# A change to a kernel

A Trainium2 kernel in raw Bass for eight cores. Each change is traced through the code before it is run; then its result is given, and at the end why.

## The reference

~~~python
import jax, jax.numpy as jnp
from jax import lax
import numpy as np
D_MODEL = 1024
BATCH = 8
SEQ = 4096
DEPTH = 2
N_EVEN = (DEPTH + 1) // 2
N_ODD = DEPTH // 2
EPS = 1e-6
A_WIDTH = D_MODEL // 2
CONV_WIDTH = 3
B_WIDTH = D_MODEL // 2
HG_HEADS = 4
HG_DK = B_WIDTH // HG_HEADS
HG_DV = B_WIDTH // HG_HEADS
HG_CHUNK = 64
IN0_SIZES = (A_WIDTH, A_WIDTH, A_WIDTH, B_WIDTH, B_WIDTH, B_WIDTH, B_WIDTH)
IN0_COLS = sum(IN0_SIZES)
IN0_SPLITS = tuple(int(s) for s in np.cumsum(IN0_SIZES)[:-1])
GM_WIDTH = D_MODEL
GM_GROUPS = 4
GM_CHUNK = 128
D_FF = 4 * D_MODEL
kernel_name = "hybrid_conv_hgrn2_gmlp_adaln"
def rmsnorm(x, g):
    xf = x.astype(jnp.float32)
    inv = lax.rsqrt(jnp.mean(xf * xf, axis=-1, keepdims=True) + EPS)
    return (xf * inv).astype(x.dtype) * g
def layernorm(x, g, b):
    xf = x.astype(jnp.float32)
    mu = jnp.mean(xf, axis=-1, keepdims=True)
    xc = xf - mu
    inv = lax.rsqrt(jnp.mean(xc * xc, axis=-1, keepdims=True) + EPS)
    return (xc * inv).astype(x.dtype) * g + b
def ada_modulation(c, w, b):
    m = jnp.einsum('bd,de->be', jax.nn.silu(c), w) + b
    return jnp.split(m[:, None, :], 6, axis=-1)
def short_conv_mixer(gate_b, gate_c, h, w_conv, b_conv):
    z = gate_c * h
    s = z.shape[1]
    zp = jnp.pad(z, ((0, 0), (CONV_WIDTH - 1, 0), (0, 0)))
    conv = b_conv
    for tap in range(CONV_WIDTH):
        conv = conv + zp[:, tap:tap + s, :] * w_conv[tap]
    return gate_b * conv
def hgrn2_mixer(q, f_logit, i, g, lower_bound, gain):
    f32 = jnp.float32
    bsz, s, _ = q.shape
    n_chunks = s // HG_CHUNK
    lb = lower_bound.astype(f32)
    f = lb + (1.0 - lb) * jax.nn.sigmoid(f_logit.astype(f32))
    log_f = jnp.log(f)
    k = 1.0 - f
    def to_chunks(t, d):
        return t.reshape(bsz, n_chunks, HG_CHUNK, HG_HEADS, d).transpose(1, 0, 3, 2, 4)
    qc = to_chunks(q.astype(f32), HG_DK)
    kc = to_chunks(k, HG_DK)
    lfc = to_chunks(log_f, HG_DK)
    vc = to_chunks(i.astype(f32), HG_DV)
    causal = jnp.tril(jnp.ones((HG_CHUNK, HG_CHUNK), dtype=bool))[:, :, None]
    def step(state, inp):
        qb, kb, lfb, vb = inp
        cum = jnp.cumsum(lfb, axis=2)
        o_inter = jnp.einsum('bhck,bhkv->bhcv', qb * jnp.exp(cum), state)
        diff = cum[:, :, :, None, :] - cum[:, :, None, :, :]
        decay = jnp.exp(jnp.where(causal, diff, -jnp.inf))
        scores = jnp.einsum('bhtk,bhtsk,bhsk->bhts', qb, decay, kb)
        o_intra = jnp.einsum('bhts,bhsv->bhtv', scores, vb)
        last = cum[:, :, -1:, :]
        k_dec = kb * jnp.exp(last - cum)
        new_state = (jnp.exp(last[:, :, 0, :])[..., None] * state
                     + jnp.einsum('bhck,bhcv->bhkv', k_dec, vb))
        return new_state, o_inter + o_intra
    s0 = jnp.zeros((bsz, HG_HEADS, HG_DK, HG_DV), f32)
    _, o = lax.scan(step, s0, (qc, kc, lfc, vc))
    o = o.transpose(1, 0, 3, 2, 4).reshape(bsz, s, HG_HEADS, HG_DV)
    o = o * lax.rsqrt(jnp.mean(o * o, axis=-1, keepdims=True) + EPS)
    o = o.reshape(bsz, s, HG_HEADS * HG_DV) * gain.astype(f32) * jax.nn.silu(g.astype(f32))
    return o.astype(q.dtype)
def spatial_gating_mixer(z, ln_g, ln_b, w_s, b_s):
    u, v = jnp.split(z, 2, axis=-1)
    v = layernorm(v, ln_g, ln_b)
    bsz, s, e = v.shape
    vc = v.reshape(bsz, s // GM_CHUNK, GM_CHUNK, GM_GROUPS, e // GM_GROUPS)
    mask = jnp.tril(jnp.ones((GM_CHUNK, GM_CHUNK), dtype=w_s.dtype))
    w = w_s * mask
    mixed = jnp.einsum('gts,bnsgd->bntgd', w, vc) + b_s.T[None, None, :, :, None]
    return u * mixed.reshape(bsz, s, e)
def setup_inputs(seed: int = 0) -> dict:
    key = jax.random.key(seed)
    ks = jax.random.split(key, 24)
    nrm = jax.random.normal
    D = D_MODEL
    inp = {}
    inp["x"] = nrm(ks[0], (BATCH, SEQ, D), jnp.float32)
    inp["c"] = nrm(ks[1], (BATCH, D), jnp.float32)
    inp["ada_w"] = nrm(ks[2], (DEPTH, D, 6 * D), jnp.float32) * D ** -0.5
    inp["ada_b"] = nrm(ks[3], (DEPTH, 6 * D), jnp.float32) * 0.02
    inp["norm_mix_g"] = 1.0 + 0.02 * nrm(ks[4], (DEPTH, D), jnp.float32)
    inp["norm_ffn_g"] = 1.0 + 0.02 * nrm(ks[5], (DEPTH, D), jnp.float32)
    inp["w_in0"] = nrm(ks[6], (N_EVEN, D, IN0_COLS), jnp.float32) * D ** -0.5
    inp["conv_w"] = nrm(ks[7], (N_EVEN, CONV_WIDTH, A_WIDTH), jnp.float32) * CONV_WIDTH ** -0.5
    inp["conv_b"] = 0.02 * nrm(ks[8], (N_EVEN, A_WIDTH), jnp.float32)
    inp["hg_lb"] = 0.5 * nrm(ks[9], (DEPTH + 1, B_WIDTH), jnp.float32)
    inp["hg_gain"] = 1.0 + 0.02 * nrm(ks[10], (N_EVEN, B_WIDTH), jnp.float32)
    inp["w_out0"] = nrm(ks[11], (N_EVEN, A_WIDTH + B_WIDTH, D), jnp.float32) * (A_WIDTH + B_WIDTH) ** -0.5
    inp["w_in1"] = nrm(ks[12], (N_ODD, D, 2 * GM_WIDTH), jnp.float32) * D ** -0.5
    inp["b_in1"] = 0.02 * nrm(ks[13], (N_ODD, 2 * GM_WIDTH), jnp.float32)
    inp["gm_ln_g"] = 1.0 + 0.02 * nrm(ks[14], (N_ODD, GM_WIDTH), jnp.float32)
    inp["gm_ln_b"] = 0.02 * nrm(ks[15], (N_ODD, GM_WIDTH), jnp.float32)
    inp["gm_ws"] = nrm(ks[16], (N_ODD, GM_GROUPS, GM_CHUNK, GM_CHUNK), jnp.float32) * GM_CHUNK ** -0.5
    inp["gm_bs"] = 1.0 + 0.02 * nrm(ks[17], (N_ODD, GM_GROUPS, GM_CHUNK), jnp.float32)
    inp["w_out1"] = nrm(ks[18], (N_ODD, GM_WIDTH, D), jnp.float32) * GM_WIDTH ** -0.5
    inp["w_ff1"] = nrm(ks[19], (DEPTH, D, D_FF), jnp.float32) * D ** -0.5
    inp["w_ff2"] = nrm(ks[20], (DEPTH, D_FF, D), jnp.float32) * D_FF ** -0.5
    inp["final_g"] = 1.0 + 0.02 * nrm(ks[21], (D,), jnp.float32)
    return inp
def reference(x, c, ada_w, ada_b, norm_mix_g, norm_ffn_g, w_in0, conv_w, conv_b,
              hg_lb, hg_gain, w_out0, w_in1, b_in1, gm_ln_g, gm_ln_b, gm_ws, gm_bs,
              w_out1, w_ff1, w_ff2, final_g):
    lower_bounds = jnp.cumsum(jax.nn.softmax(hg_lb.astype(jnp.float32), axis=0), axis=0)
    for layer in range(DEPTH):
        sh1, sc1, g1, sh2, sc2, g2 = ada_modulation(c, ada_w[layer], ada_b[layer])
        h = rmsnorm(x, norm_mix_g[layer]) * (1.0 + sc1) + sh1
        j = layer // 2
        if layer % 2 == 0:
            p = jnp.einsum('bsd,de->bse', h, w_in0[j])
            a_b, a_c, a_h, b_q, b_f, b_i, b_g = jnp.split(p, IN0_SPLITS, axis=-1)
            y_a = short_conv_mixer(a_b, a_c, a_h, conv_w[j], conv_b[j])
            y_b = hgrn2_mixer(b_q, b_f, b_i, b_g, lower_bounds[layer], hg_gain[j])
            y = jnp.einsum('bse,ed->bsd', jnp.concatenate([y_a, y_b], axis=-1), w_out0[j])
        else:
            z = jax.nn.gelu(jnp.einsum('bsd,de->bse', h, w_in1[j]) + b_in1[j])
            y = spatial_gating_mixer(z, gm_ln_g[j], gm_ln_b[j], gm_ws[j], gm_bs[j])
            y = jnp.einsum('bse,ed->bsd', y, w_out1[j])
        x = x + g1 * y
        h = rmsnorm(x, norm_ffn_g[layer]) * (1.0 + sc2) + sh2
        hid = jnp.square(jax.nn.relu(jnp.einsum('bsd,df->bsf', h, w_ff1[layer])))
        x = x + g2 * jnp.einsum('bsf,fd->bsd', hid, w_ff2[layer])
    return rmsnorm(x, final_g)
~~~

## The kernel

This version passes the check below. Parts that the changes do not touch are left out, as marked.

~~~python
import contextlib
import numpy as np
import concourse.bass as bass
import concourse.mybir as mybir
from concourse.bass_utils import run_bass_kernel_spmd
F32 = mybir.dt.float32
BF16 = mybir.dt.bfloat16
AF = mybir.ActivationFunctionType
ALU = mybir.AluOpType
D = 1024
S = 4096
TT = 512
NT = S // TT
# ... lines 14 to 26 left out
V_LNB = 192
# ... lines 28 to 52 left out
class DSem:
    __slots__ = ("h", "count", "last", "i")
    def __init__(self, handle, i):
# ... lines 56 to 58 left out
        self.last = None
# ... lines 60 to 64 left out
class Prog:
# ... lines 66 to 77 left out
    def dsem(self):
        n = len(self.dsems)
        if n == len(self.handles):
            self.handles.append(self.stack.enter_context(self.nc.semaphore("d%d" % n)))
        d = DSem(self.handles[n], n)
        self.dsems.append(d)
        return d
    def bank(self):
# ... lines 86 to 91 left out
        self.banks.append(b)
        return b
    def buf(self, name, lo, size):
        b = Buf(name, lo, lo + size)
        for o in self.ranged:
            if o.lo < b.hi and b.lo < o.hi:
                b.over.append(o)
                o.over.append(b)
        self.ranged.append(b)
        return b
    def op(self, q, fn, reads=(), writes=(), cost=0.1, dsem=None, table=None, nbytes=0, after=()):
# ... lines 103 to 105 left out
        preds = set(a.i for a in after if a is not None)
        for b in reads:
            assert b.w is not None or b.lo < 0, b.name
            if b.w is not None:
                preds.add(b.w)
            for x in b.over:
                if x.w is not None:
                    preds.add(x.w)
        for b in writes:
            if b.w is not None:
                preds.add(b.w)
            preds.update(b.r)
            for x in b.over:
                if x.w is not None:
                    preds.add(x.w)
                preds.update(x.r)
        if dsem is not None:
            if dsem.last is not None:
                preds.add(dsem.last)
            dsem.last = o.i
# ... lines 126 to 133 left out
        for b in reads:
            if b.w != o.i:
                b.r.append(o.i)
# ... lines 137 to 142 left out
        o.take = []
        o.holds = set(b.hold for b in list(reads) + list(writes) if b.hold is not None)
        for n in sorted(o.holds):
            if not self.banks[n].users:
                o.take.append(n)
            self.banks[n].users.append(o.i)
        for p in o.preds:
            self.ops[p].succs.append(o.i)
        self.ops.append(o)
# ... lines 152 to 154 left out
    def schedule(self):
# ... lines 156 to 168 left out
        for o in ops:
            if o.npred == 0:
                future[o.q].append((0.0, o.key, o.i))
        left = len(ops)
        while left:
            best = None
            for q in ENGINES:
                if avail[q]:
                    t = free[q]
                elif future[q]:
# ... lines 179 to 209 left out
            if q == "act" and o.table is not None and o.table != table:
                table = o.table
                order[q].append(("table", table))
# ... lines 213 to 222 left out
            for n in o.holds:
                busers[n] -= 1
                b = where[n]
                blast[b].append(o.i)
# ... lines 227 to 229 left out
            order[q].append(("op", o))
            glob.append(o)
            left -= 1
            for s_ in o.succs:
                x = ops[s_]
                x.npred -= 1
                if x.npred == 0:
# ... lines 237 to 242 left out
                    future[x.q].append((r, x.key, x.i))
# ... lines 244 to 246 left out
    def place_waits(self, glob, order):
# ... lines 248 to 252 left out
        for n, o in enumerate(glob):
# ... lines 254 to 256 left out
            for p in sorted(o.preds, key=lambda p: -pos[p]):
# ... lines 258 to 263 left out
                w.append((s, v))
# ... lines 265 to 278 left out
        for q in ENGINES:
            lst = []
            for kind, x in order[q]:
                if kind == "table":
                    lst.append(("t", x))
# ... lines 284 to 287 left out
                for s, v in best.items():
                    lst.append(("w", self.handle(s), v))
                if x.dsem is None:
                    lst.append(("o", x.fn, self.sem[q], 1))
                else:
                    lst.append(("o", x.fn, x.dsem.h, 16))
            self.q[q] = lst
        for q in ENGINES:
            if count[q]:
                self.q["sp"].append(("w", self.sem[q], count[q]))
        for d in self.dsems:
            if d.count:
                self.q["sp"].append(("w", d.h, d.count))
    def handle(self, s):
        return self.sem[s[1]] if s[0] == "q" else self.dsems[s[1]].h
    def emit(self, qn, eng):
        for th in self.q[qn]:
            if th[0] == "w":
                eng.wait_ge(th[1], th[2])
            elif th[0] == "t":
# ... lines 308 to 310 left out
SLOT = 8192
AR = 51680 * 4
KB = 1024
def build_program(ntiles=NT):
# ... lines 315 to 330 left out
    with contextlib.ExitStack() as stack:
# ... lines 332 to 345 left out
        ps = stack.enter_context(nc.psum_tensor("ps", [128, 8, 512], F32))
# ... lines 347 to 350 left out
        def record(P):
# ... lines 352 to 355 left out
            b_consts, b_vcol, b_small, b_sil, b_lb = Buf("consts"), Buf("vcol"), Buf("small"), Buf("sil"), Buf("lb")
            b_mod = [[Buf("mod%d_%d" % (l, g)) for g in range(6)] for l in range(2)]
            b_s1 = [[Buf("s1_%d_%d" % (l, w)) for w in range(2)] for l in range(2)]
            xsb = [[Buf("xs%d_%d" % (t, c)) for c in range(8)] for t in range(NT)]
            def view(off, shape, dtype):
# ... lines 361 to 371 left out
                elif len(shape) == 4:
                    v = v.rearrange("p (a b c) -> p a b c", b=shape[2], c=shape[3])
                return v, sz
            class Region:
                def __init__(self, start, end=AR):
                    self.o = int(start)
                    self.end = int(end)
                def take(self, name, shape, dtype, nbuf=1):
                    v, sz = view(self.o, shape, dtype)
                    sz = (sz + 31) // 32 * 32
                    per = sz // nbuf
                    bufs = [P.buf("%s%d" % (name, i), self.o + i * per, per) for i in range(nbuf)]
                    self.o += sz
                    assert self.o <= self.end, (name, self.o, self.end)
                    return v, bufs
# ... lines 387 to 396 left out
            def stt(out, in0, scalar, in1, op0, op1, reads, writes, cost=0.75):
                return P.op("dve", lambda e: e.scalar_tensor_tensor(out=out, in0=in0, scalar=scalar, in1=in1, op0=op0,
                                                                    op1=op1), reads, writes, cost)
# ... lines 400 to 405 left out
            def dma(q, out, in_, reads, writes, ds, nbytes, after=()):
                return P.op(q, lambda e: e.dma_start(out=out, in_=in_), reads, writes, 0.4, dsem=ds, nbytes=nbytes,
                            after=after)
# ... lines 409 to 412 left out
            def group8(bk, lhs, rhs, reads, n=8, start=True, stop=True, cost=1.73):
                pairs = [(lhs(k), rhs(k)) for k in range(n)]
                def f(e):
                    ins = None
                    for k, (a, b) in enumerate(pairs):
                        ins = mm(e, ps[:, bk, :], a, b, start and k == 0, stop and k == n - 1)
# ... lines 419 to 425 left out
            def vc(base, i):
                return vcol[:, base + i:base + i + 1]
            wslot = [P.buf("wslot%d" % k, k * SLOT, SLOT) for k in range(16)]
            wds = [P.dsem() for _ in range(16)]
            wlast = []
            def pool_dma(out, in_, reads, writes, ds, nbytes):
                o = dma("pool", out, in_, reads, writes, ds, nbytes, after=[wlast[-4]] if len(wlast) >= 4 else [])
                wlast.append(o)
# ... lines 434 to 444 left out
            RS = Region(196 * 1024)
# ... lines 446 to 452 left out
            for t in range(2):
                bk = next_main()
                P.op("pe", lambda e, t=t, bk=bk: e.transpose(out=ps[:, bk, 0:128], in_=vrow[:, t, :], identity=ident),
                     [b_vrow, b_consts], [bank[bk]], 0.3)
                P.op("dve", lambda e, t=t, bk=bk: e.tensor_copy(out=vcol[:, t * 128:(t + 1) * 128], in_=ps[:, bk, 0:128]),
                     [bank[bk]], [b_vcol], 0.3)
            act(siluc[:], vcol[:, V_C:V_C + 8], AF.Silu, [b_vcol], [b_sil], 0.25, T_SILU)
            act(etmp[:, 0:12], vcol[:, V_HGLB:V_HGLB + 12], AF.Exp, [b_vcol], [b_lb], 0.25, T_EXP)
            tt(etmp[:, 12:16], etmp[:, 0:4], etmp[:, 4:8], ALU.add, [b_lb], [b_lb], 0.1)
            tt(etmp[:, 12:16], etmp[:, 12:16], etmp[:, 8:12], ALU.add, [b_lb], [b_lb], 0.1)
            P.op("dve", lambda e: e.reciprocal(out=etmp[:, 12:16], in_=etmp[:, 12:16]), [b_lb], [b_lb], 0.1)
            tt(lbc[:, 0:4], etmp[:, 0:4], etmp[:, 12:16], ALU.mult, [b_lb], [b_lb], 0.1)
            ts(lbc[:, 4:8], lbc[:, 0:4], -0.5, 0.5, ALU.mult, ALU.add, [b_lb], [b_lb], 0.1)
            ts(lbc[:, 8:12], lbc[:, 0:4], 0.5, 0.5, ALU.mult, ALU.add, [b_lb], [b_lb], 0.1)
# ... lines 467 to 470 left out
            def ada_piece(l, pc, ap, b, ds):
# ... lines 472 to 474 left out
                def f(e):
                    ins = None
                    for es in range(2):
                        for kc in range(8):
                            ins = mm(e, ps[:, bk, es:es + 1], ap[:, kc, es * 128:(es + 1) * 128], siluc[:, kc:kc + 1],
# ... lines 480 to 484 left out
                tt(modc[:, col:col + 2], ps[:, bk, 0:2], vcol[:, V_ADAB + col:V_ADAB + col + 2], ALU.add,
                   [bank[bk], b_vcol], [b_mod[l][grp]], 0.15)
                if pc % 4 == 3 and grp in (1, 4):
# ... lines 488 to 490 left out
                    stt(s1c[:, o:o + 8], modc[:, l * 48 + grp * 8:l * 48 + grp * 8 + 8], 1.0, vcol[:, base:base + 8],
                        ALU.add, ALU.mult, [b_mod[l][grp], b_vcol], [b_s1[l][w]], 0.15)
            RM = Region(72 * KB, 144 * KB)
# ... lines 494 to 511 left out
            RM = Region(144 * KB, 160 * KB)
# ... lines 513 to 515 left out
            RM = Region(160 * KB, 176 * KB)
            xr, xrb = RM.take("xr", [128, 8, TT], F32, 8)
            RM = Region(176 * KB)
# ... lines 519 to 521 left out
            RM = Region(186.25 * KB)
# ... lines 523 to 533 left out
            xls = [P.dsem() for _ in range(8)]
            xss = [P.dsem() for _ in range(8)]
            nx = {}
            def x_load(ring, src, sbufs, c, t):
# ... lines 538 to 541 left out
                dma("sp", xr[:, s, :], src[c, :, t * TT:(t + 1) * TT], sbufs, [xrb[s]], xls[s], 1 << 18)
# ... lines 543 to 551 left out
            def norm_inv(bk, invB, b_inv):
                act(invB, ps[:, bk, :], AF.Ln, [bank[bk], b_small], [b_inv], 0.7, T_EXP, epsc[:, 0:1])
                act(invB, invB, AF.Exp, [b_inv], [b_inv], 0.6, T_EXP, scale=-0.5)
            def norm_b(l, which, t, src, sb_of, xr, xrb, h, hb, invB, b_inv, tmp, tmpb):
                sh = 0 if which == 0 else 3
                for c in range(8):
                    s = x_load((xr, xrb, 0), src, sb_of(t, c), c, t)
                    tb = c % 2
                    tt(tmp[:, tb, :], xr[:, s, :], invB, ALU.mult, [xrb[s], b_inv], [tmpb[tb]])
# ... lines 561 to 565 left out
            def m0_norm(t):
                p = t % 2
                norm(0, 0, t, x_d, lambda t, c: [], xr, xrb, hTs[p], hTbs[p],
                     invB, b_inv, tmp, tmpb)
            WV, WF, WQ, WG, WC, WH, WB, WO0, WO1 = range(9)
            win = {k: slot_view(k, "k") for k in range(9)}
            def m0_proj(t, slot, j, after=()):
# ... lines 573 to 575 left out
                group8(bk, lambda k: w[:, k, j * 128:(j + 1) * 128], lambda k: hTs[p][:, k, :],
                       [wslot[slot]] + hTbs[p] + list(after))
                return bk
            def m0_v(t, g):
                p = t % 2
                bk = next_main()
                w = win[WV]
                group8(bk, lambda k: hTs[p][:, k, g * 128:(g + 1) * 128], lambda k: w[:, k, :],
                       [wslot[WV]] + hTbs[p])
                act(vts[p][:, g, :], ps[:, bk, :], AF.Copy, [bank[bk]], [vtbs[p][g]])
            def m0_f(t, j):
                s = (j % 2) * 5
                bk = m0_proj(t, WF, j)
                act(G[:, s, :], ps[:, bk, :], AF.Tanh, [bank[bk]], [Gb[s]], table=T_SILU, scale=0.5)
            def m0_g(t, j):
                bk = m0_proj(t, WG, j)
                act(sg[:, j, :], ps[:, bk, :], AF.Silu, [bank[bk]], [sgb[j]], table=T_SILU)
            def c8(ap, t=64):
                return ap.rearrange("p (c t) -> p c t", t=t)
            def m0_gates(t, j):
# ... lines 596 to 604 left out
                ts(a2, a0, -1.0, 1.0, ALU.mult, ALU.add, [b0], [b2])
                P.op("dve", lambda e: e.tensor_tensor_scan(out=a3, data0=cmask, data1=a1, initial=0.0, op0=ALU.mult,
                                                           op1=ALU.add), [b1, b_consts], [b3], 1.22)
# ... lines 608 to 614 left out
                tt(el[:, u, :], c8(a4)[:, :, 31], c8(a4)[:, :, 63], ALU.mult, [b4], [elb[u]], 0.1)
                tt(KO(0), v4(a2), v4(a1), ALU.mult, [b2, b1], [Kb[u]])
                tt(KO(512), v4(a2), v4(a0), ALU.mult, [b2, b0], [Kb[u]])
                tt(KS0, KD0, c8(a4)[:, :, 63:64].to_broadcast([128, 8, 32]), ALU.mult,
                   [Kb[u], b4], [Kb[u]], 0.4)
                bk = m0_proj(t, WQ, j, [b3])
                stt(Q[:, 2 * u, :], ps[:, bk, :], la(j), a4, ALU.mult, ALU.mult, [bank[bk], b4, b_lb], [Qb[2 * u]])
                tt(c8(Q[:, 2 * u + 1, :])[:, :, 0:32], c8(Q[:, 2 * u, :])[:, :, 32:64],
                   c8(a4)[:, :, 31:32].to_broadcast([128, 8, 32]), ALU.mult, [Qb[2 * u], b4], [Qb[2 * u + 1]], 0.4)
            def m0_unit(t, j):
# ... lines 625 to 629 left out
                psT = ps[:, BT, :].bitcast(BF16)
# ... lines 631 to 639 left out
                def fS(e):
                    ins = None
                    for g in range(4):
                        for I in range(2):
                            lhs = Kf[:, u * 1568 + I * 512 + g * 128:u * 1568 + I * 512 + g * 128 + 128]
                            rhs = Q4[:, 0, 2 * g:2 * g + 2, I * 32:I * 32 + 32]
                            out = ps[:, BSC, g * 128:(g + 1) * 128].rearrange("p (c t) -> p c t", t=64)[:, :, I * 32:I * 32 + 32]
# ... lines 647 to 649 left out
                tt(scT[:, u, :].rearrange("p (g t) -> p g t", t=128), ps[:, BSC, :].rearrange("p (g t) -> p g t", t=128),
                   maskbd.unsqueeze(1).to_broadcast([128, 4, 128]), ALU.mult, [bank[BSC], b_consts], [scTb[u]])
                BU = [next_main(), next_main()]
                def fU(e):
                    ins = None
                    for half in range(2):
                        r0 = half * 64
                        for g in range(4):
                            ins = mm(e, ps[:, BU[half], g * 128:(g + 1) * 128], kdT[r0:r0 + 64, u, g * 128:(g + 1) * 128],
# ... lines 659 to 662 left out
                def fI(e):
                    ins = None
                    for g in range(4):
                        ins = mm(e, ps[:, BO, g * 128:(g + 1) * 128], vts[p][:, g, j * 128:(j + 1) * 128],
# ... lines 667 to 670 left out
                for c in range(8):
# ... lines 672 to 674 left out
                    stt(dst, src, el[:, u, c:c + 1], ps[:, bk, (c // 2) * 128:(c // 2) * 128 + 128], ALU.mult, ALU.add,
# ... lines 676 to 682 left out
                for part in range(2):
                    def fX(e, part=part):
                        ins = None
                        for c in range(part * 4, part * 4 + 4):
                            ins = mm(e, ps[:, BO, c * 64:(c + 1) * 64].rearrange("p (a t) -> p a t", t=32),
# ... lines 688 to 690 left out
                act(osq, ps[:, BO, :], AF.Square, [bank[BO]], [osqb])
                BZ = next_main()
                P.op("pe", lambda e: mm(e, ps[:, BZ, :], ones128[:], osq, True, True), [osqb, b_small], [bank[BZ]], 0.25)
                act(invo, ps[:, BZ, :], AF.Ln, [bank[BZ], b_small], [invob], 0.7, T_EXP, epsc[:, 0:1])
                act(invo, invo, AF.Exp, [invob], [invob], 0.6, T_EXP, scale=-0.5)
                stt(t1, ps[:, BO, :], vc(V_GAIN, j), sg[:, j, :], ALU.mult, ALU.mult, [bank[BO], osqb, sgb[j], b_vcol], [t1b])
                tt(ycB[:, j, :], t1, invo, ALU.mult, [t1b, invob], [ycBb[j]])
            def m0_conv(t, j):
                p = t % 2
                r = j % 2
                bk = m0_proj(t, WC, j)
                act(acv[:, r, :], ps[:, bk, :], AF.Copy, [bank[bk]], [acvb[r]])
                bk = m0_proj(t, WH, j, [acvb[r]])
                act(zz[:, r, 0:2], hal[:, j, 0:2], AF.Copy, [halb[j]], [zzb[r]], 0.22)
                tt(zz[:, r, 2:TT + 2], ps[:, bk, :], acv[:, r, :], ALU.mult, [bank[bk], acvb[r]], [zzb[r]])
                act(acc[:, r, :], zz[:, r, 2:TT + 2], AF.Identity, [zzb[r], b_vcol], [accb[r]], 0.75, bias=vc(V_CONVB, j),
                    scale=vc(V_CONVW, 8 + j))
                act(hal[:, j, 0:2], zz[:, r, TT:TT + 2], AF.Copy, [zzb[r]], [halb[j]], 0.22)
                for tap in (1, 0):
                    stt(acc[:, r, :], zz[:, r, tap:tap + TT], vc(V_CONVW, tap * 4 + j), acc[:, r, :], ALU.mult, ALU.add,
                        [zzb[r], accb[r], b_vcol], [accb[r]])
                bk = m0_proj(t, WB, j, [zzb[r]])
                tt(ycAs[p][:, j, :], ps[:, bk, :], acc[:, r, :], ALU.mult, [bank[bk], accb[r]], [ycAbs[p][j]])
            def m0_out(t):
                p = t % 2
                for c in range(8):
                    s = x_load((xr, xrb, 4), x_d, [], c, t)
                    bk = next_main()
                    w = win[WO0 + c // 4]
                    group8(bk, lambda k: w[:, k, (c % 4) * 128:(c % 4) * 128 + 128],
                           lambda k: ycAs[p][:, k, :] if k < 4 else ycB[:, k - 4, :],
                           [wslot[WO0 + c // 4]] + ycAbs[p] + ycBb)
                    stt(xr[:, s, :], ps[:, bk, :], mod(0, 2, c), xr[:, s, :], ALU.mult, ALU.add,
                        [bank[bk], xrb[s], b_mod[0][2]], [xrb[s]])
                    dma("sp", xs_d[c, :, t * TT:(t + 1) * TT], xr[:, s, :], [xrb[s]], [xsb[t][c]], xss[s], 1 << 18)
            for n in range(8):
                v, _ = view(n * 4096, [128, 8, 256], BF16)
                b = P.buf("ada0_%d" % n, n * 4096, 4096)
                ada_piece(0, n, v, b, P.dsem())
            xst = []
            for t in range(2):
                xv, xvb = Region(G0 if t == 0 else 7 * SLOT).take("x0_%d" % t, [128, 8, TT], F32, 8)
# ... lines 733 to 739 stand in the diff
            memset(Sc[:], 0.0, Scb)
            memset(Kf, 0.0, Kb)
            for t in range(2):
                xv, xvb = xst[t]
                h, hb = hTs[t], hTbs[t]
                for c in range(8):
                    act(h[:, c, :], xv[:, c, :], AF.Square, [xvb[c]], [hb[c]])
                bk = next_main()
                group8(bk, lambda k: onesD[:], lambda k: h[:, k, :], [b_small] + hb)
                norm_inv(bk, invB, b_inv)
                for c in range(8):
                    tt(xv[:, c, :], xv[:, c, :], invB, ALU.mult, [xvb[c], b_inv], [xvb[c]])
# ... lines 752 to 763 stand in the diff
                load_w(WO0 + k, "k", wo0v[:, :, k * 512:(k + 1) * 512])
            def m0_pair(t, j):
                for i in (j, j + 1):
                    m0_f(t, i)
                for i in (j, j + 1):
                    m0_g(t, i)
            def m0_step_ada(t, k):
                if t < 6:
                    for n in m0_ada[4 + 2 * t + k:5 + 2 * t + k]:
                        ada_piece(0, n, ad1, ad1b, ad1s)
            def ffn(l, final, m1s, m2s):
                w1 = [slot_view(k, "k") for k in m1s]
                w2 = [slot_view(k, "w") for k in m2s]
                v1 = wff1_d[l].rearrange("(kc p) e -> p kc e", p=128)
                v2 = wff2_d[l].rearrange("(fc p) d -> p fc d", p=128)
                ho, xo = (144, 128) if final else (128, 144)
                hid, hidb = Region(ho * KB).take("hid%d" % l, [128, 16, TT], BF16, 16)
                xa0, xab0 = Region(xo * KB).take("fx0%d" % l, [128, 8, TT], F32, 8)
                R = Region(160 * KB)
                xa1, xab1 = R.take("fx1%d" % l, [128, 8, TT], F32, 8)
                xas, xabs = [xa0, xa1], [xab0, xab1]
                h, hb = R.take("fh%d" % l, [128, 8, TT], BF16, 8)
                rt, rtb = R.take("frt%d" % l, [128, 2, TT], BF16, 2)
                R = Region(186.25 * KB)
                inv, (invb_,) = R.take("finv%d" % l, [128, TT], F32)
                if final:
                    tm, tmb = R.take("ftm%d" % l, [128, 1, TT], F32, 1)
                    fiv, (fivb,) = R.take("ffiv%d" % l, [128, TT], F32)
                    fsq, fsqb = R.take("fsq%d" % l, [128, 8, TT], BF16, 8)
                else:
                    tm, tmb = R.take("ftm%d" % l, [128, 2, TT], F32, 2)
                    adr = [R.take("fad%d_%d" % (l, i), [128, 8, 256], BF16) for i in range(2)]
                    ads = [P.dsem(), P.dsem()]
                lsem = [[P.dsem() for _ in range(4)] for _ in range(2)]
                ssem = [[P.dsem() for _ in range(4)] for _ in range(2)]
                def load(t):
                    xa, xab = xas[t % 2], xabs[t % 2]
                    for q in range(4):
                        dma("sp", xa[:, 2 * q:2 * q + 2, :],
                            xs_d[2 * q:2 * q + 2, :, t * TT:(t + 1) * TT].rearrange("c p t -> p c t"),
                            xsb[t][2 * q:2 * q + 2], xab[2 * q:2 * q + 2], lsem[t % 2][q], 1 << 19)
                def norm_f(t):
# ... lines 806 to 810 left out
                    act(inv, ps[:, bk, :], AF.Ln, [bank[bk], b_small], [invb_], 0.7, T_EXP, epsc[:, 0:1])
                    act(inv, inv, AF.Exp, [invb_], [invb_], 0.6, T_EXP, scale=-0.5)
                    for c in range(8):
                        tb = c % len(tmb)
                        tt(tm[:, tb, :], xa[:, c, :], inv, ALU.mult, [xab[c], invb_], [tmb[tb]])
                        act(h[:, c, :], tm[:, tb, :], AF.Identity, [tmb[tb], b_mod[l][3], b_s1[l][1]], [hb[c]], 0.75,
                            bias=mod(l, 3, c), scale=scol(l, 1, c))
                def ff1(t, half):
                    for fl in range(16):
# ... lines 820 to 825 left out
                        act(rt[:, r, :], ps[:, bk, :], AF.Relu, [bank[bk]], [rtb[r]])
                        tt(hid[:, fl, :], rt[:, r, :], rt[:, r, :], ALU.mult, [rtb[r]], [hidb[fl]], 0.43)
                def ff2(t, half):
                    xa, xab = xas[t % 2], xabs[t % 2]
                    for c in range(8):
# ... lines 831 to 838 left out
                        stt(xa[:, c, :], ps[:, bk, :], mod(l, 5, c), xa[:, c, :], ALU.mult, ALU.add,
# ... lines 840 to 848 left out
                def final_norm(t):
                    xa, xab = xas[t % 2], xabs[t % 2]
                    bk = next_main()
                    group8(bk, lambda k: onesD[:], lambda k: fsq[:, k, :], [b_small] + fsqb)
                    act(fiv, ps[:, bk, :], AF.Ln, [bank[bk], b_small], [fivb], 0.7, T_EXP, epsc[:, 0:1])
                    act(fiv, fiv, AF.Exp, [fivb], [fivb], 0.6, T_EXP, scale=-0.5)
                    for c in range(8):
                        stt(xa[:, c, :], xa[:, c, :], vc(V_FING, c), fiv, ALU.mult, ALU.mult,
                            [xab[c], fivb, b_vcol], [xab[c]])
                    store(t, out_d, [Buf("o") for _ in range(8)])
                def pre():
                    P.key_shift = -300
                    load(0)
                    norm_f(0)
                    P.key_shift = 0
                def run(hook):
                    for half in range(2):
                        for i in range(half * 4, half * 4 + 4):
                            load_w(m1s[i], "k", v1[:, :, i * 512:(i + 1) * 512])
                        for i in range(half * 4, half * 4 + 4):
                            load_w(m2s[i], "w", v2[:, i * 4:(i + 1) * 4, :])
                    for t in range(NT):
                        if not final and 1 <= t <= 6:
                            for n in range(4 * (t - 1), 4 * t):
                                ada_piece(1, n, adr[n % 2][0], adr[n % 2][1][0], ads[n % 2])
                        if t + 1 < NT:
                            load(t + 1)
                        ff1(t, 0)
                        ff2(t, 0)
                        ff1(t, 1)
                        if t + 1 < NT:
                            norm_f(t + 1)
                        if t == NT - 1 and hook is not None:
                            hook()
                        ff2(t, 1)
                        if final:
                            final_norm(t)
                        else:
                            store(t, xs_d, xsb[t])
                return pre, run
            def m1():
# ... lines 890 to 899 stand in the diff
                uT, ub = R.take("u", [128, 8, TT], BF16, 8)
                ym, ymb = R.take("ym", [128, 8, TT], BF16, 8)
                R = Region(128 * KB)
                gv, gvb = R.take("gv", [128, 8, 512], F32, 8)
                xr, xrb = R.take("m1x", [128, 8, TT], F32, 8)
                h1, hb1 = R.take("m1h1", [128, 8, TT], BF16, 8)
                t1, t1b = R.take("m1t", [128, 2, TT], F32, 2)
                R = Region(176 * KB)
                h0, hb0 = R.take("m1h0", [128, 8, TT], BF16, 8)
                hs, hbs = [h0, h1], [hb0, hb1]
                wmT, (wmb,) = R.take("wmT", [128, 4, 128], BF16)
                onb, (onbb,) = R.take("onb", [128, 128], BF16)
                st6, st6b = R.take("st6", [128, 4, 16], F32, 4)
                mv, (mvb,) = R.take("mv", [128, 4, 2], F32)
                rs, (rsb,) = R.take("rs", [128, 4], F32)
                nb, (nbb,) = R.take("nb", [128, 4], F32)
                R = Region(186.25 * KB)
                invB, (b_inv,) = R.take("m1inv", [128, TT], F32)
                tmp, tmpb = R.take("m1tmp", [128, 2, TT], F32, 2)
                bvB, (bvb,) = R.take("bvB", [128, D], F32)
                gp, gpb = R.take("gp", [128, 2, 512], F32, 2)
                xb = lambda t, c: [xsb[t][c]]
                nbk = {}
                def n1a(t):
                    nbk[t] = norm_a(t, xs_d, xb, xr, xrb, sq, sqb)
                def n1i(t):
# ... lines 926 to 931 stand in the diff
                    bk = next_main()
                    w = wi[2 + hh]
                    group8(bk, lambda k: h[:, k, g * 128:(g + 1) * 128], lambda k: w[:, k, :], [wslot[hh]] + hb)
                    tt(gp[:, hh, :], ps[:, bk, :], bvB[:, hh * 512:(hh + 1) * 512], ALU.add, [bank[bk], bvb], [gpb[hh]])
                    act(gv[:, k, :], gp[:, hh, :], AF.Gelu_apprx_tanh, [gpb[hh]], [gvb[k]], table=T_GELU)
                    P.op("dve", lambda e: e.bn_stats(out=st6[:, g, hh * 6:hh * 6 + 6], in_=gv[:, k, :]),
                         [gvb[k]], [st6b[g]], 0.69)
                    if hh:
                        P.op("dve", lambda e: e.bn_aggr(out=mv[:, g, :], in_=st6[:, g, 0:12]), [st6b[g]], [mvb], 0.21)
                def v_rs():
                    act(rs, mv[:, :, 1], AF.Ln, [mvb, b_small], [rsb], 0.25, T_EXP, epsc[:, 0:1])
                    act(rs, rs, AF.Exp, [rsb], [rsb], 0.25, T_EXP, scale=-0.5)
                    stt(nb, mv[:, :, 0], -1.0, rs, ALU.mult, ALU.mult, [mvb, rsb], [nbb], 0.1)
                def v_ln():
                    for g in range(4):
                        gg = gv[:, 2 * g:2 * g + 2, :].rearrange("p a b -> p (a b)")
                        rd = [gvb[2 * g], gvb[2 * g + 1], rsb, nbb]
                        if g % 2 == 0:
                            act(vn[:, g, :], gg, AF.Identity, rd, [vnb[g]], 1.3, bias=nb[:, g:g + 1], scale=rs[:, g:g + 1])
                        else:
                            ts(vn[:, g, :], gg, rs[:, g:g + 1], nb[:, g:g + 1], ALU.mult, ALU.add, rd, [vnb[g]], 0.8)
                def u_mm(t, ec):
                    h, hb = hs[t % 2], hbs[t % 2]
                    bk = next_main()
                    w = wi[ec // 4]
                    group8(bk, lambda k: w[:, k, (ec % 4) * 128:(ec % 4) * 128 + 128], lambda k: h[:, k, :],
                           [wslot[2 + ec // 4]] + hb)
                    act(uT[:, ec, :], ps[:, bk, :], AF.Gelu_apprx_tanh, [bank[bk], b_vcol], [ub[ec]], 0.69, T_GELU,
                        vc(V_BIN1U, ec))
                def c_mm(ec):
                    bk = next_main()
                    def f(e):
                        ins = None
                        for g in range(4):
                            ins = mm(e, ps[:, bk, g * 128:(g + 1) * 128], vn[:, g, ec * 128:(ec + 1) * 128],
                                     wmT[:, ec // 2, :], True, True)
                        return ins
                    P.op("pe", f, vnb + [wmb], [bank[bk]], 0.4)
                    r = ec % 2
                    stt(t1[:, r, :].rearrange("p (g t) -> p g t", t=128),
                        ps[:, bk, :].rearrange("p (g t) -> p g t", t=128), vc(V_LNG, ec),
                        RB[:, ec, :].unsqueeze(1).to_broadcast([128, 4, 128]), ALU.mult, ALU.add,
                        [bank[bk], b_vcol, RBb[ec]], [t1b[r]])
                    tt(ym[:, ec, :], t1[:, r, :], uT[:, ec, :], ALU.mult, [t1b[r], ub[ec]], [ymb[ec]])
                def o_part(t):
                    for c in range(8):
                        s = x_load((xr, xrb, 4), xs_d, [xsb[t][c]], c, t)
                        bk = next_main()
                        w = wo[c // 4]
                        group8(bk, lambda k: w[:, k, (c % 4) * 128:(c % 4) * 128 + 128], lambda k: ym[:, k, :],
                               [wslot[4 + c // 4]] + ymb)
                        stt(xr[:, s, :], ps[:, bk, :], mod(l, 2, c), xr[:, s, :], ALU.mult, ALU.add,
                            [bank[bk], xrb[s], b_mod[l][2]], [xrb[s]])
                        dma("sp", xs_d[c, :, t * TT:(t + 1) * TT], xr[:, s, :], [xrb[s]], [xsb[t][c]], xss[s], 1 << 18)
                def pre():
                    P.key_shift = -300
                    d1, d2, d3 = P.dsem(), P.dsem(), P.dsem()
                    dma("sp", bvB, rows_d[0:1, R_BV:R_BV + D].partition_broadcast(128), [], [bvb], d1, 1 << 19)
                    dma("sp", bsB, rows_d[0:1, R_BS:R_BS + 512].partition_broadcast(128), [], [bsb], d2, 1 << 18)
                    dma("sp", ws, gmws_d.rearrange("g t s -> t g s"), [], [wsb], d3, 1 << 18)
                    tt(ws, ws, tril.unsqueeze(1).to_broadcast([128, 4, 128]), ALU.mult, [wsb, b_consts], [wsb])
                    memset(onb, 1.0, [onbb])
                    bk0 = next_main()
                    def f(e):
                        ins = None
                        for g in range(4):
                            ins = e.transpose(out=ps[:, bk0, g * 128:(g + 1) * 128], in_=ws[:, g, :], identity=ident)
                        return ins
                    P.op("pe", f, [wsb, b_consts], [bank[bk0]], 0.8)
                    act(wmT, ps[:, bk0, :].rearrange("p (g t) -> p g t", t=128), AF.Copy, [bank[bk0]], [wmb])
# ... lines 1002 to 1016 stand in the diff
                        load_w(4 + i, "k", wo1v[:, :, i * 512:(i + 1) * 512])
                    for k in range(8):
                        v_mm(0, k)
                    n1a(1)
                    v_rs()
                    n1i(1)
                    v_ln()
                    n1b(1)
                    for t in range(NT):
                        for k in range(8):
                            u_mm(t, k)
                            c_mm(k)
                            if t + 1 < NT:
                                v_mm(t + 1, k)
                            if k == 2 and t + 2 < NT:
                                n1a(t + 2)
                        if t + 1 < NT:
                            v_rs()
                            if t + 2 < NT:
                                n1i(t + 2)
                            v_ln()
                        if t + 2 < NT:
                            n1b(t + 2)
                        if t == NT - 1:
# ... lines 1041 to 1085 stand in the diff
            f0_run(m1_pre)
            m1_run()
            f1[1](None)
        handles, assign = [], None
        for _ in range(2):
            P = Prog(nc, stack, sems, handles, assign)
            record(P)
            P.schedule()
            assert assign is None or assign == P.where
            assign = P.where
        with nc.Block() as block:
            @block.tensor
            def _(e):
                P.emit("pe", e)
            @block.scalar
            def _(e):
                P.emit("act", e)
            @block.vector
            def _(e):
                P.emit("dve", e)
            @block.gpsimd
            def _(e):
                P.emit("pool", e)
            @block.sync
            def _(e):
                P.emit("sp", e)
    return nc
def make_consts():
    c = np.zeros((128, NCONST), np.float32)
    c[:, C_ID:C_ID + 128] = np.eye(128, dtype=np.float32)
    s = np.arange(128)[:, None]
    t = np.arange(128)[None, :]
    c[:, C_MBD:C_MBD + 128] = ((s // 64 == t // 64) & (s <= t)).astype(np.float32)
    c[:, C_TRIL:C_TRIL + 128] = (t <= s).astype(np.float32)
    cm = np.ones((512,), np.float32)
    cm[::32] = 0.0
    c[:, C_CMASK:C_CMASK + 512] = cm[None, :]
    return c
def make_vecs(b, c, ada_b, norm_mix_g, norm_ffn_g, conv_w, conv_b, hg_lb, hg_gain, b_in1, final_g, gm_ln_g, gm_ln_b):
    v = np.zeros((NVEC, 128), np.float32)
# ... lines 1126 to 1137 left out
    v[V_LNB:V_LNB + 8] = gm_ln_b[0].reshape(8, 128)
    return v
def make_in_maps(x, c, ada_w, ada_b, norm_mix_g, norm_ffn_g, w_in0, conv_w, conv_b, hg_lb, hg_gain, w_out0,
# ... lines 1141 to 1151 left out
    for b in range(NCORES):
# ... lines 1153 to 1156 left out
        maps.append(m)
# ... lines 1158 to 1166 left out
~~~

## The check

Each version is built for the chip and then run in the instruction-level simulator with its race detector on. The run must end, and the outputs must be finite and agree with the reference within bounds. A version can fail by a data race, a semaphore race, a deadlock, NaN or inf, wrong values, a read of memory that it has not written, or a refusal by the build. The simulator fills memory that was never written with NaN and refuses most reads of bytes that still belong to an earlier tile.

## Change 1, to the kernel above

~~~diff
--- before.py
+++ after.py
@@ -733,7 +733,7 @@
                 xst.append((xv, xvb))
                 for q in range(4):
                     dma("sp", xv[:, 2 * q:2 * q + 2, :], x_d[2 * q:2 * q + 2, :, t * TT:(t + 1) * TT].rearrange("c p t -> p c t"),
-                        [], xvb[2 * q:2 * q + 2], xls[t * 4 + q], 1 << 19)
+                        [], xvb[2 * q:2 * q + 2], xls[t * 4 + q], 1 << 19, after=wlast[-1:] if t else ())
             for k, ch in ((WV, 5), (WC, 1), (WH, 2), (WB, 0), (WF, 4), (WG, 6), (WQ, 3)):
                 load_w(k, "k", w0v[:, :, ch * 512:(ch + 1) * 512])
             memset(hal[:], 0.0, halb)
@@ -752,12 +752,10 @@
                     act(h[:, c, :], xv[:, c, :], AF.Identity, [xvb[c], b_mod[0][0], b_s1[0][0]], [hb[c]], 0.75,
                         bias=mod(0, 0, c), scale=scol(0, 0, c))
             m0_ada = [8, 9, 10, 11] + list(range(12, 24))
-            for t in range(2):
-                for g in range(4):
-                    m0_v(t, g)
-            for t in range(2):
-                for j in range(4):
-                    m0_conv(t, j)
+            for g in range(4):
+                m0_v(0, g)
+            for j in range(4):
+                m0_conv(0, j)
             for n in m0_ada[:4]:
                 ada_piece(0, n, ad1, ad1b, ad1s)
             for k in range(2):
@@ -890,10 +888,10 @@
                 l = 1
                 wi = [slot_view((k + 2) % 4, "k") for k in range(4)]
                 wo = [slot_view(4 + k, "k") for k in range(2)]
-                R = Region(80 * KB, 88 * KB)
-                RB, RBb = R.take("RB", [128, 8, 128], F32, 8)
+                R = Region(88 * KB, 96 * KB)
                 bsB, (bsb,) = R.take("bsB", [128, 512], F32)
                 ws, (wsb,) = R.take("ws", [128, 4, 128], F32)
+                RB, RBb = Region(120 * KB).take("RB", [128, 8, 128], F32, 8)
                 R = Region(88 * KB, 128 * KB)
                 sq, sqb = R.take("m1sq", [128, 8, TT], BF16, 8)
                 vn, vnb = R.take("vn", [128, 4, D], BF16, 4)
@@ -926,6 +924,7 @@
                     norm_inv(nbk[t], invB, b_inv)
                 def n1b(t):
                     norm_b(1, 0, t, xs_d, xb, xr, xrb, hs[t % 2], hbs[t % 2], invB, b_inv, tmp, tmpb)
+                rbk = []
                 def v_mm(t, k):
                     h, hb = hs[t % 2], hbs[t % 2]
                     g, hh = k // 2, k % 2
@@ -1002,15 +1001,17 @@
                     bk1 = next_main()
                     P.op("pe", lambda e: mm(e, ps[:, bk1, :], onb, wmT.rearrange("p g t -> p (g t)"), True, True),
                          [onbb, wmb], [bank[bk1]], 0.25)
-                    for ec in range(8):
-                        g = ec // 2
-                        stt(RB[:, ec, :], ps[:, bk1, g * 128:(g + 1) * 128], vc(V_LNB, ec), bsB[:, g * 128:(g + 1) * 128],
-                            ALU.mult, ALU.add, [bank[bk1], b_vcol, bsb], [RBb[ec]], 0.35)
+                    rbk.append(bk1)
                     n1a(0)
                     n1i(0)
                     n1b(0)
                     P.key_shift = 0
                 def run():
+                    bk1 = rbk[0]
+                    for ec in range(8):
+                        g = ec // 2
+                        stt(RB[:, ec, :], ps[:, bk1, g * 128:(g + 1) * 128], vc(V_LNB, ec), bsB[:, g * 128:(g + 1) * 128],
+                            ALU.mult, ALU.add, [bank[bk1], b_vcol, bsb], [RBb[ec]], 0.35)
                     for i in (2, 3, 0, 1):
                         load_w((i + 2) % 4, "k", w1v[:, :, i * 512:(i + 1) * 512])
                     for i in range(2):
@@ -1041,45 +1042,41 @@
                             f1[0]()
                         o_part(t)
                 return pre, run
-            f1 = ffn(1, True, [6, 7, 8, 9, 2, 3, 11, 12], [0, 1, 10, 13, 4, 5, 14, 15])
+            f1 = ffn(1, True, [6, 7, 8, 9, 3, 11, 12, 13], [10, 0, 1, 2, 14, 4, 5, 15])
             m0_pair(0, 0)
             m0_gates(0, 0)
+            conv_next = [4]
+            def m0_conv_upto(n):
+                while conv_next[0] < min(n, 4 * NT):
+                    m0_conv(conv_next[0] // 4, conv_next[0] % 4)
+                    conv_next[0] += 1
+            AHEAD = 3
             for t in range(NT):
                 last = t == NT - 1
+                if 2 <= t + 1 < NT:
+                    m0_norm(t + 1)
                 m0_gates(t, 1)
                 m0_unit(t, 0)
-                if t >= 2:
-                    m0_conv(t, 0)
-                if 2 <= t + 1 < NT:
-                    m0_norm(t + 1)
+                m0_conv_upto(4 * t + 1 + AHEAD)
                 m0_pair(t, 2)
                 m0_gates(t, 2)
-                if last:
-                    m0_conv(t, 1)
                 m0_unit(t, 1)
-                if last:
-                    m0_conv(t, 2)
-                elif t >= 2:
-                    m0_conv(t, 1)
+                m0_conv_upto(4 * t + 2 + AHEAD)
                 m0_step_ada(t, 0)
                 m0_gates(t, 3)
-                if last:
-                    m0_conv(t, 3)
                 m0_unit(t, 2)
-                if t >= 2 and not last:
-                    m0_conv(t, 2)
+                m0_conv_upto(4 * t + 3 + AHEAD)
                 if t + 1 < NT:
                     m0_pair(t + 1, 0)
                     m0_gates(t + 1, 0)
                 m0_unit(t, 3)
-                if t >= 2 and not last:
-                    m0_conv(t, 3)
+                m0_conv_upto(4 * t + 4 + AHEAD)
                 m0_step_ada(t, 1)
-                if 2 <= t + 1 < NT:
+                if t + 1 < NT:
                     for g in range(4):
                         m0_v(t + 1, g)
                 if last:
-                    f0_pre, f0_run = ffn(0, False, [WV, WF, WG, WQ, WO0, WO1, 10, 11], [WC, WH, WB, 9, 12, 13, 14, 15])
+                    f0_pre, f0_run = ffn(0, False, [WC, WH, WB, WV, WO0, WO1, 10, 11], [WF, WG, WQ, 9, 12, 13, 14, 15])
                     f0_pre()
                 m0_out(t)
             m1_pre, m1_run = m1()
~~~

### Trace

1. The hunks in order.
   - Startup load: the second x tile's DMA gains `after=wlast[-1:] if t else ()`.
   - `m0_v` and `m0_conv` run up front for tile 0 only.
   - In `m1`, `bsB` and `ws` go to `Region(88 * KB, 96 * KB)` and `RB` to `Region(120 * KB)`; they were in 80 to 88 KB.
   - A list `rbk` is added. The PSUM bank `bk1` is stored in it, and the eight `stt` ops writing `RB` move from `pre` to the head of `run`.
   - Slot lists of `f0` and `f1` are permuted.
   - The main loop gets `m0_conv_upto`, `AHEAD = 3`, an earlier `m0_norm(t + 1)`, and `m0_v(t + 1, g)` for every following tile.

2. Does the new `after` hold a legal value? `wlast` receives the object `o` returned by `dma`, and `P.op` evaluates `a.i for a in after`. A one-element slice or an empty list both work. The edge points to an earlier op, so it cannot form a cycle.

3. Are the conv units complete and in order? Tile 0 gives units 0 to 3, and `conv_next` starts at 4.
   - At t=0 the bounds are 4, 5, 6, 7, recording units 4, 5, 6, which are (1,0), (1,1), (1,2).
   - At t=1 the bounds are 8, 9, 10, 11, recording (1,3), (2,0), (2,1), (2,2). `m0_out(1)` then reads `ycAs[1]` with all four parts written.
   - At t=4 the bounds are 20 to 23, recording units 19 to 22, that is (4,3), (5,0), (5,1), (5,2).
   - At t=7 the bounds are capped by `min(n, 32)`: unit 31 runs and nothing more.
   
   `hal[:, j]` is carried in tile order for each j. Unit (2,0) writes `ycAs[0]` after `m0_out(0)` was recorded, and `op` adds that reader as a predecessor.

4. Is `hTs` overwritten early? `m0_norm(2)` is recorded at the top of t=1 and writes `hTs[0]`. Tile 0's users of `hTs[0]` (`m0_v(0)`, the pairs, `m0_gates(0, 3)`, the convs) were all recorded at or before t=0. Unit (2,0) follows the norm. At t=2 `m0_norm(3)` writes `hTs[1]`; the last tile 1 readers, unit (1,3) and `m0_gates(1, 3)`, lie in t=1. `m0_v(t + 1)` fills `vts[(t+1)%2]` at the end of iteration t, ahead of the units of t+1; the case t=0 is now included, replacing the removed startup call. Every tile gets its v once.

5. Are the slot lists permutations? `f0`: 4, 5, 6, 0, 7, 8, 10, 11 with 1, 3, 2, 9, 12, 13, 14, 15, all sixteen once. `f1`: 6, 7, 8, 9, 3, 11, 12, 13 with 10, 0, 1, 2, 14, 4, 5, 15, again all once. Every slot is a `P.buf` with a byte range, so a load waits for overlapping readers. `f1[1](None)` records its loads after `m1_run`, so they cannot be recorded ahead of `m1`'s uses.

6. `RB` is 8 × 128 × 4 = 4096 bytes per partition, at 120 to 124 KB, inside slot 15. `f0` reads slot 15 as its last second-half `w2` slot, in `ff2(7, 1)`, which is recorded after the hook runs `pre`. The writes of `RB` sit in `run`, recorded after that, so the order is tracked. `sq`, `vn`, `uT` and `ym` take 8 KB each from 88 KB and end at 120 KB, so `RB` meets none of them.

7. Is `bk1` still the right bank in `run`? `pre` appends it before `m1_run` reads `rbk[0]`, and `m1()` creates the list afresh per recording. The bank's users are counted through `holds`, and the moved `stt` ops count among them, so the bank stays held until they run. They read PSUM once and SBUF otherwise on the vector engine, which the Trainium skill's PSUM page allows.

8. Now `bsB` and `ws`. `bsB` is 512 × 4 = 2048 bytes, at 88 to 90 KB; `ws` follows at 90 to 92 KB. The next lines are `R = Region(88 * KB, 128 * KB)` and `sq, sqb = R.take("m1sq", [128, 8, TT], BF16, 8)`. `sq` therefore starts at 88 KB, in eight buffers of 1 KB each: `sq0` and `sq1` share all of `bsB`, and `sq2` and `sq3` share `ws`. Does either tensor die before `sq` is written?

9. `ws` does: its masking, its transpose and the copy into `wmT` are all recorded in `pre` before `n1a(0)`. For `bsB` the recorded order is its DMA in `pre`, then `rbk.append(bk1)`, then `n1a(0)`, then in `run` the `stt` with `bsB[:, g * 128:(g + 1) * 128]` as `in1`. `n1a(0)` calls `norm_a(t, xs_d, xb, xr, xrb, sq, sqb)`. The body is left out, but its arguments and the returned bank make `sq` the squares that feed the mean. So the squares of tile 0 land over `bsB` between its load and its only reads.

10. Does the dependency tracker save this? The overlap lists make the squares wait for the `bsB` DMA, and make the `stt` wait for the writes to `sq0` and `sq1`. That rules out a race, but it fixes the damaging order: load, overwrite, read. The printed `assert b.w is not None` is met by the DMA; the lines that update write state are left out, and nothing printed clears `bsb.w`.

11. What is read? Each 32-bit word at 88 to 90 KB holds two bf16 squares. As fp32 its upper half is one finite nonnegative square, so no NaN follows. `gm_bs` is about 1.0 ± 0.02 and equal across partitions for a given t; the replacement varies by partition and column with the activations. `RB` enters every `t1` and `ym` of layer 1, for all tiles, so the error reaches the whole output through `w_out1`.

12. Weighed: steps 2 to 7 close, and the ordering in step 10 excludes a race. The fault of steps 8 to 11 is certain on every schedule. The forecast is a run that ends with finite outputs far from the reference, since the spatial bias is replaced by squares of tile 0.

Verdict before the run: it gives wrong values (chance of passing: 4 in 100).

### Result

The version gave wrong values.

~~~text
output 0 (8, 4096, 1024): relative error 9.903e-01 (under 2e-2 is asked for); farthest at (3, 3259, 684): -12.822341918945312 for 1.206462025642395
~~~

## Trying a fix

Steps 8 to 11 found this fault: the finite -12.82 for 1.206, relative error 0.9903, fits `RB` built from squares in `bsB`. `bsB` needs bytes unwritten between its DMA and the `stt`; `gp1`'s 198.25 to 200.25 KB are idle then, and slot 10 stays free.

~~~diff
--- before.py
+++ after.py
@@ -890,5 +890,5 @@
                 wo = [slot_view(4 + k, "k") for k in range(2)]
                 R = Region(88 * KB, 96 * KB)
-                bsB, (bsb,) = R.take("bsB", [128, 512], F32)
+                bsB, (bsb,) = Region(198.25 * KB).take("bsB", [128, 512], F32)
                 ws, (wsb,) = R.take("ws", [128, 4, 128], F32)
                 RB, RBb = Region(120 * KB).take("RB", [128, 8, 128], F32, 8)
~~~

`gp1` is first written by `v_mm(0, 1)`, recorded after the `RB` writes, and `f0`'s `fad0_1` there is last read before the hook. `P.buf` links the overlaps, and 200.25 KB stays under `AR`. `ws` moves to 88 KB and still dies before `n1a(0)`. One more PSUM bank may wait for `RB`, though `gv` already waits for the same `ff2(7, 1)`. A second wrong value hidden by the first is possible but unlikely. Chance of passing: 90 in 100.

The patched version passed the check.

The pass confirms that `bsB` needed bytes that stay unwritten until the `stt` ops; the patched version was not run on a chip. The patch cures the fault. The load of `bsB` now waits for the last use of `fad0_1`, and the write of `gp1` in `v_mm(0, 1)` for the `stt` reads. The rest of the change stays. Recording the load in `run`, ahead of the `stt` ops, should also serve (not run).

## Why change 1 failed

The rule comes from `op`: overlapping buffers are ordered as recorded, and their contents are not preserved. Before the change, the `stt` reads were recorded ahead of `n1a(0)`, and `bsB` lay below `sq`; either was enough. The same ordered overwrite would give wrong values on a chip (not run).

The trace in hindsight. The forecast was right. Steps 8 and 9 decided it, and both hold. The recount agrees on conv units 4 to 6 at t=0, 19 to 22 at t=4 and 31 last, and both slot lists hold all sixteen slots.

Step 9 rested on the left-out body of `norm_a`, and step 7 on partly left-out bank bookkeeping. The patched version keeps the conv order, the slot lists, the held bank and `RB` at 120 KB, so the doubts of steps 2 to 7 are settled for the simulator.

To carry over. When a read is moved later past other recorded ops, or an operand is moved to other bytes, add up the byte range of each operand and check whether any op recorded between its write and that read writes an overlapping buffer; here the tracker in `op` ordered such an overwrite and did not refuse it.
